# A change to a kernel

A Trainium2 kernel in raw Bass. Each change is traced through the code before it is run; then its result is given, and at the end why.

## The inputs

From the reference program:

~~~python
D_MODEL = 1024
BATCH = 1
SEQ = 512
DEPTH = 2
CHUNK = 64
N_MIXERS = 2
N_A = (DEPTH + 1) // 2
N_B = DEPTH // 2
N_HEADS_A = 16
HEAD_DIM_A = D_MODEL // N_HEADS_A
Q_BLOCK = 128
D_RNN = D_MODEL
N_BLOCKS_B = 8
BLOCK_B = D_RNN // N_BLOCKS_B
CONV_B = 4
LRU_C = 8.0
D_FF = 2816
CONV_F = 3
D_PLE = 256
LN_EPS = 1e-5
ALPHA = (2.0 * DEPTH) ** 0.25
BETA = (8.0 * DEPTH) ** -0.25
kernel_name = "fox_rglru_deepnorm_convffn_hybrid"
~~~

The reference program's inputs, by name, type and shape:

~~~text
x: float32 [1, 512, 1024]
p: float32 [2, 1, 512, 256]
a_w_in: float32 [1, 1024, 3088]
a_b_f: float32 [1, 16]
a_w_out: float32 [1, 1024, 1024]
b_w_in: float32 [1, 1024, 2048]
b_conv_w: float32 [1, 4, 1024]
b_conv_b: float32 [1, 1024]
b_w_a: float32 [1, 8, 128, 128]
b_b_a: float32 [1, 8, 128]
b_w_i: float32 [1, 8, 128, 128]
b_b_i: float32 [1, 8, 128]
b_lam: float32 [1, 1024]
b_w_out: float32 [1, 1024, 1024]
f_w_up: float32 [2, 1024, 5632]
f_conv_w: float32 [2, 3, 5632]
f_conv_b: float32 [2, 5632]
f_w_down: float32 [2, 2816, 1024]
ln1_g: float32 [2, 1024]
ln1_b: float32 [2, 1024]
ln2_g: float32 [2, 1024]
ln2_b: float32 [2, 1024]
ple_w: float32 [2, 256, 1024]
ple_gate_w: float32 [2, 1024, 1024]
ple_gate_b: float32 [2, 1024]
~~~

## The kernel

This version passes the check below. Parts that the changes do not touch are left out, as marked.

~~~python
from contextlib import ExitStack
import concourse.bass as bass
from concourse import mybir
F32 = mybir.dt.float32
F32R = mybir.dt.float32r
BF16 = mybir.dt.bfloat16
ALU = mybir.AluOpType
ACT = mybir.ActivationFunctionType
AX_X = mybir.AxisListType.X
P = 128
SEQ = 512
D_MODEL = 1024
DEPTH = 2
HEADS = 16
HEAD_DIM = D_MODEL // HEADS
D_FF = 2816
D_PLE = 256
CONV_F = 3
CONV_B = 4
LN_EPS = 1e-5
ALPHA = (2.0 * DEPTH) ** 0.25
KT = D_MODEL // P
FT = D_FF // P
PAIRS = HEADS // 2
QT = SEQ // P
UNIT = KT * P
TOGETHER = 5
OUT_TOGETHER = (5, 5)
SHIFT_TILES = 3
SLOTS = 4
TURN_AT = 2
FIRST_AT = (1, 1, 4, 5, 6)
SECOND_AT = (0, 0, 2, 3, 4)
PARTS_AT = 4
GATES_AT = (1, 4)
PLE_AT = (1, 3)
EMB_READ = (0, 3, 5, 6, 7, 8, 8, 8, 8, 8)
MASKED = -3.0e38
LOG1P_TERMS = [1.0 / (2 * n + 1) for n in range(9)]
COLS = {}
def _columns():
    at = 0
    for layer in range(DEPTH):
        for name, n in (("ln1_g", KT), ("ln1_b", KT), ("ln2_g", KT), ("ln2_b", KT), ("gate_b", KT),
                        ("conv", 2 * FT * (CONV_F + 1))):
            COLS[name, layer] = at
            at += n
    for name, n in (("rg_conv", KT * (CONV_B + 1)), ("rg_ba", KT), ("rg_bi", KT), ("rg_lam", KT)):
        COLS[name] = at
        at += n
    return at
N_COLS = _columns()
class Phase:
    def __init__(self, slots, iters, widths, first, filled, lead):
        self.slots, self.iters, self.widths, self.first, self.filled, self.lead = (
            slots, iters, widths, first, filled, lead)
    def unit(self, i, r):
        return i * len(self.slots) + (self.first + r)
    def fills(self, i, r):
        s = self.slots[r]
        return i * self.slots.count(s) + (self.filled[s] + self.slots[:r + 1].count(s))
    def slot_free(self, i, r):
        return i * len(self.slots) + (self.first + r + 1 + SLOTS - self.lead[r])
    def done(self, i, r):
        return i * len(self.slots) + (self.first + r + 1 + SLOTS)
def plan():
# ... lines 67 to 74 left out
    phases, first, last, filled = {}, 0, [-SLOTS] * SLOTS, [0] * SLOTS
    for name, slots, iters, widths in want:
        lead = [SLOTS] * len(slots)
        before, at = list(filled), first
# ... lines 79 to 84 left out
        phases[name] = Phase(slots, iters, (widths * len(slots))[:len(slots)], first, before, lead)
        first = at
    return phases
def hybrid_trunk_kernel(nc, xT, pT, w_square, w_down, w_forget, b_forget, w_lru, columns, outT):
    phases = plan()
    with ExitStack() as ctx:
        def sem(name):
            return ctx.enter_context(nc.semaphore(name))
        start = (nc.sbuf_base + 63) // 64 * 64
        size = 207 * 1024
        ctx.enter_context(nc.sbuf_tensor("arena", [P, size // 4], F32))
        at = [start]
        def place(name, shape, dt, where=None):
            n = 4 if dt != BF16 else 2
            for k in shape[1:]:
                n *= k
            n = (n + 63) // 64 * 64
            where = at if where is None else where
            t = nc.alloc_sbuf_tensor_at(name, shape, dt, offset=where[0])
            where[0] += n
            assert where[0] <= start + size, name
            return t
# ... lines 107 to 133 left out
        p_lo = place("p_lo", [P, 2, SEQ], F32R, a)
        shared = at[0]
        a = [shared]
        h_hi = place("h_hi", [P, FT, SEQ], F32R, a)
        h_lo = place("h_lo", [P, FT, SEQ], F32R, a)
        a = [shared]
        mix_hi = place("mix_hi", [P, KT, SEQ], F32R, a)
        mix_lo = place("mix_lo", [P, KT, SEQ], F32R, a)
        b = list(a)
        q_ext = place("q_ext", [P, 2, SEQ], F32, a)
        k_ext = place("k_ext", [P, 2, SEQ], F32, a)
        v_chan = place("v_chan", [P, SEQ], F32, a)
        v_tok = place("v_tok", [P, QT, P], F32, a)
        tri = QT * (QT + 1) // 2 * P
        probs = place("probs", [P, 2, tri], F32, a)
        probs_t = place("probs_t", [P, tri], F32, a)
        z_chan = place("z_chan", [HEADS, SEQ], F32, a)
        fg = place("fg", [P, 6, QT * HEADS], F32, a)
        up_to = place("up_to", [P, SEQ], F32, a)
        c_rows = place("c_rows", [HEADS, SEQ], F32, a)
        wf = place("wf", [P, KT, HEADS], F32, a)
        bf = place("bf", [HEADS, 1], F32, a)
        stat = place("stat", [P, 2, 12], F32, a)
        a = list(b)
        w_ai = place("w_ai", [P, 2, 2 * P], F32, a)
        conv_x = place("conv_x", [P, 2, SEQ], F32, a)
        half_t = place("half_t", [P, 2, SEQ], F32, a)
        decay = place("decay", [P, 2, SEQ], F32, a)
        drive = place("drive", [P, SEQ], F32, a)
# ... lines 163 to 167 left out
        next_at = shared + 2 * FT * SEQ * 4 - 2 * KT * SEQ * 4
        assert a[0] <= next_at
        a = [b[0] + 4 * 4 * P]
        emb = place("emb", [P, KT, SEQ], F32, a)
        assert a[0] <= next_at
        a = [next_at]
        next_hi = place("next_hi", [P, KT, SEQ], F32R, a)
        next_lo = place("next_lo", [P, KT, SEQ], F32R, a)
        banks = [ctx.enter_context(nc.psum_tensor(f"bank{n}", [P, SEQ], F32)) for n in range(8)]
        c_dram = nc.dram_tensor("forget_rows", (HEADS, SEQ), F32, kind="Internal").ap()
        unit_loaded = [sem(f"unit_loaded{s}") for s in range(SLOTS)]
        unit_split = sem("unit_split")
        unit_used = sem("unit_used")
        x_loaded = [sem(f"x_loaded{n}") for n in range(KT // 2)]
        fg_w_loaded, cols_loaded = sem("fg_w_loaded"), sem("cols_loaded")
        consts_set = sem("consts_set")
        x_hi_ready, x_lo_ready = sem("x_hi_ready"), sem("x_lo_ready")
        mix_hi_ready, mix_lo_ready = sem("mix_hi_ready"), sem("mix_lo_ready")
        fg_done, fg_chan, fg_turned, fg_abs, fg_exp, fg_steps, fg_summed, fg_rows = (
            sem(n) for n in ("fg_done", "fg_chan", "fg_turned", "fg_abs", "fg_exp", "fg_steps", "fg_summed",
                             "fg_rows"))
        fg_stored, row_loaded = sem("fg_stored"), sem("row_loaded")
        q_read, kv_read = sem("q_read"), sem("kv_read")
        vt_done, vt_read = sem("vt_done"), sem("vt_read")
        s_done, max_ready, exp_ready, probs_ready = (sem("s_done"), sem("max_ready"), sem("exp_ready"),
                                                     sem("probs_ready"))
        pt_done, pt_read, pv_done = sem("pt_done"), sem("pt_read"), sem("pv_done")
        o_read = sem("o_read")
        tile_read = {n: sem(f"{n}_read") for n in phases if n not in ("qkv", "rg")}
        part_sum, shift_done, shift_ready, parts_ready, sum_ready, mean_done, var_done, var_ready = (
            sem(n) for n in ("part_sum", "shift_done", "shift_ready", "parts_ready", "sum_ready", "mean_done",
                             "var_done", "var_ready"))
# ... lines 200 to 214 left out
        def tail(widths, r):
            return sum(widths[:r % 3])
        def one(t, m):
            return t[:, m, :] if isinstance(m, int) else t[:, bass.ds(m, 1), :].rearrange("p a n -> p (a n)")
        def next_tiles(r):
            return ((), (0,), (1,), (2, 3))[r]
# ... lines 221 to 251 left out
        def _(pool):
            pool.sem_inc(unit_split, SLOTS)
            pool.memset(waiter[:], 0.0)
            pool.memset(shift_of[:], 1.0 / (SHIFT_TILES * P))
            pool.memset(mean_of[:], 1.0 / D_MODEL)
            pool.memset(less_shift[:], -1.0 / P)
            pool.memset(ident[:], 1.0)
            pool.memset(ident_bf[:], 1.0)
            pool.memset(mask_bf[:], 0.0)
            pool.memset(up_to[:], 1.0)
            pool.drain()
            pool.memset(q_ext[HEAD_DIM:HEAD_DIM + 1, :, :], 1.0)
            pool.drain()
            for m in (ident, ident_bf):
                pool.affine_select(out=m[:], in_=m[:], compare_op=ALU.is_equal, fill=0.0, base=0,
                                   pattern=[[-1, P]], channel_multiplier=1)
            pool.affine_select(out=up_to[:, 0:P], in_=up_to[:, 0:P], compare_op=ALU.is_ge, fill=0.0, base=0,
                               pattern=[[1, P]], channel_multiplier=-1)
            pool.affine_select(out=mask_bf[:], in_=mask_bf[:], compare_op=ALU.is_ge, fill=MASKED, base=0,
                               pattern=[[-1, P]], channel_multiplier=1)
            pool.drain()
            pool.sem_inc(consts_set, 1)
            for ph in phases.values():
                with pool.Fori(0, ph.iters) as i:
                    for r, s in enumerate(ph.slots):
                        w = ph.widths[r]
                        pool.wait_ge(unit_loaded[s], ph.fills(i, r) * 16)
                        pool.wait_ge(unit_used, ph.slot_free(i, r))
                        pool.tensor_tensor(waiter[:], waiter[:], waiter[:], ALU.mult)
                        pool.drain()
                        pool.tensor_scalar(w_hi[:, s, 0:w], stage[:, s, 0:w], 1.0, 0.0, ALU.mult, ALU.add)
                        pool.drain()
                        pool.tensor_tensor(w_lo[:, s, 0:w], stage[:, s, 0:w], w_hi[:, s, 0:w].bitcast(F32),
                                           ALU.subtract).then_inc(unit_split, 1)
        @block.tensor
        def _(pe):
            pe.sem_inc(unit_used, SLOTS)
            def unit_ready(ph, i, r):
                pe.wait_ge(unit_split, ph.done(i, r))
            def three(out, s, c, m_hi, m_lo, first, last):
                pe.matmul(out, w_hi[:, s, c:c + P], m_hi, start=first, stop=False)
                pe.matmul(out, w_hi[:, s, c:c + P], m_lo, start=False, stop=False)
                return pe.matmul(out, w_lo[:, s, c:c + P], m_hi, start=False, stop=last)
            def whole_tile(ph, i, r, bank, hi, lo, beside={}):
                unit_ready(ph, i, r)
                for k in range(KT):
                    if k - 1 in beside:
                        beside[k - 1]()
                    mm = three(banks[bank][:], ph.slots[r], k * P, hi[:, k, :], lo[:, k, :], k == 0, k == KT - 1)
                mm.then_inc(unit_used, 1)
            def norm_shift(n):
                pe.wait_ge(part_sum, n + 1)
                pe.matmul(banks[6][:], shift_of[:], part_total[:], start=True, stop=True).then_inc(shift_done, 1)
            def token_sums(c, src, weights, start, stop):
                for t in range(QT):
                    mm = pe.matmul(banks[6][:, c + t:c + t + 1], src[:, t * P:(t + 1) * P], weights,
                                   start=start and t == 0, stop=stop, skip_group_check=True)
                return mm
            def norm_parts(n, step):
                if step == 0:
                    pe.wait_ge(parts_ready, n + 1)
                    pe.matmul(banks[7][:], mean_of[:], total[:], start=True, stop=False)
                    token_sums(0, shift, less_shift[:], True, False)
                if step == 1:
                    token_sums(0, total, mean_of[:, 0:1], False, False)
                if step == 2:
                    token_sums(QT, squares, mean_of[:, 0:1], False, False)
            def norm_sums(n):
                pe.wait_ge(sum_ready, n + 1)
                pe.matmul(banks[7][:], mean_of[:], x[:, KT - 1, :], start=False, stop=True).then_inc(mean_done, 1)
                token_sums(0, x[:, KT - 1, :], mean_of[:, 0:1], False, True)
                pe.wait_ge(square_done, (n + 1) * KT)
                token_sums(QT, dist[:, (KT - 1) % 2, :], mean_of[:, 0:1], False, True).then_inc(var_done, 1)
            def norm_spread(n):
                for t in range(QT):
                    pe.wait_ge(diag_ready, n * QT + t + 1)
                    mm = pe.matmul(banks[6][:, t * P:(t + 1) * P], mean_of[:], dist[:, 0, t * P:(t + 1) * P],
                                   start=True, stop=True, skip_group_check=True)
                mm.then_inc(spread_done, 1)
# ... lines 331 to 336 left out
            def turn_forget():
                pe.wait_ge(consts_set, 1)
                pe.wait_ge(fg_chan, 1)
                for t in range(QT):
                    mm = pe.transpose(banks[6][:, t * HEADS:(t + 1) * HEADS], z_chan[:, t * P:(t + 1) * P],
                                      ident[0:HEADS, 0:HEADS])
                mm.then_inc(fg_turned, 1)
            def sum_forget():
                pe.wait_ge(fg_steps, 1)
                for t in range(QT):
                    mm = pe.matmul(banks[7][0:HEADS, t * P:SEQ], fg[:, 5, t * HEADS:(t + 1) * HEADS],
                                   up_to[:, 0:SEQ - t * P], start=(t == 0), stop=(t == QT - 1),
                                   skip_group_check=True)
                mm.then_inc(fg_summed, 1)
            qkv = phases["qkv"]
            S_AT = [(3, 384), (4, 0), (3, 0), (2, 0)]
            def project(j, r, bank, beside={}):
                whole_tile(qkv, j, r, bank, x_hi, x_lo, beside)
            def scores(j, h):
                pe.wait_ge(exp_ready, j * 8 + (h * 4))
                if h == 0:
                    pe.wait_ge(q_read, j + 1)
                    pe.wait_ge(kv_read, j * 2 + 2)
                    pe.wait_ge(row_loaded, j * 16 + 16)
                for t in (3, 2, 0, 1):
                    bank, c = S_AT[t]
                    w = (t + 1) * P
                    pe.matmul(banks[bank][:, c:c + w], q_ext[0:HEAD_DIM + 1, h, t * P:(t + 1) * P],
                              k_ext[0:HEAD_DIM + 1, h, 0:w], start=True, stop=False, skip_group_check=True)
                    mm = pe.matmul(banks[bank][:, c + w - P:c + w], ident_bf[:], mask_bf[:], start=False,
                                   stop=True, skip_group_check=True)
                mm.then_inc(s_done, 1)
            PT_AT = [(5, 0), (6, 0), (5, 0), (5, 256)]
            def turn_probs(j, h, step):
                if step == 0:
                    pe.wait_ge(probs_ready, j * 2 + (h + 1))
                pe.wait_ge(pt_read, j * 6 + (h * 3 + max(step, 1)))
                for kt in ((0,), (1,), (2, 3))[step]:
                    bank, c = PT_AT[kt]
                    for t in range(kt, QT):
                        a0 = (t * (t + 1) // 2 + kt) * P
                        mm = pe.transpose(banks[bank][:, c + (t - kt) * P:c + (t - kt + 1) * P],
                                          probs[:, h, a0:a0 + P], ident[:])
                mm.then_inc(pt_done, 1)
            def sum_values(j, h, tiles):
                if h == 0 and tiles[0] == 0:
                    pe.wait_ge(vt_read, j + 1)
                for kt in tiles:
                    w, c0 = (QT - kt) * P, sum(QT - t for t in range(kt)) * P
                    pe.wait_ge(pt_read, j * 6 + (h * 3 + min(kt, 2) + 2))
                    mm = pe.matmul(banks[7][h * HEAD_DIM:(h + 1) * HEAD_DIM, kt * P:SEQ],
                                   v_tok[:, kt, h * HEAD_DIM:(h + 1) * HEAD_DIM], probs_t[:, c0:c0 + w],
                                   start=(kt == 0), stop=(kt == QT - 1), skip_group_check=True)
                if tiles[-1] == QT - 1:
                    mm.then_inc(pv_done, 1)
            def turn_values(j):
                pe.wait_ge(kv_read, j * 2 + 2)
                pe.wait_ge(o_read, j + 1)
                for t in range(QT):
                    mm = pe.transpose(banks[7][:, t * P:(t + 1) * P], v_chan[:, t * P:(t + 1) * P], ident[:])
                mm.then_inc(vt_done, 1)
            def head(j, h, at):
                steps = (lambda: turn_probs(j, h, 0), lambda: turn_probs(j, h, 1),
                         lambda: turn_probs(j, h, 2), lambda: sum_values(j, h, (0, 1)),
                         lambda: sum_values(j, h, (2, 3)))
                beside = {}
                for k, step in zip(at, steps):
                    beside.setdefault(k, []).append(step)
                return {k: (lambda todo=todo: [step() for step in todo]) for k, todo in beside.items()}
            pe.wait_ge(x_lo_ready, KT)
            project(0, 0, 0, {1: turn_forget})
            project(0, 1, 1, {3: sum_forget})
            pe.wait_ge(q_read, 1)
            project(0, 2, 0)
            with pe.Fori(1, PAIRS) as j:
                scores(j - 1, 0)
                pe.wait_ge(kv_read, j * 2)
                project(j, 0, 0, {TURN_AT: lambda: turn_values(j - 1)})
                scores(j - 1, 1)
                project(j, 1, 1, head(j - 1, 0, FIRST_AT))
                pe.wait_ge(q_read, j + 1)
                project(j, 2, 0, head(j - 1, 1, SECOND_AT))
            EARLY_OUT = [(k, r) for r in range(3) for k in range(KT - 1)]
            def early_out(r, beside):
                unit_ready(phases["out0"], 0, r)
                for k, _ in EARLY_OUT[:KT - 1]:
                    if r == 0:
                        pe.wait_ge(mix_lo_ready, k + 1)
                    three(banks[r][:], phases["out0"].slots[r], k * P, mix_hi[:, k, :], mix_lo[:, k, :],
                          k == 0, False)
                    if k in beside:
                        beside[k]()
            scores(PAIRS - 1, 0)
            pe.wait_ge(kv_read, PAIRS * 2)
            early_out(0, {TURN_AT: lambda: turn_values(PAIRS - 1)})
            scores(PAIRS - 1, 1)
            early_out(1, head(PAIRS - 1, 0, FIRST_AT))
            pe.wait_ge(exp_ready, PAIRS * 8)
            early_out(2, head(PAIRS - 1, 1, SECOND_AT))
            def square_phase(name, hi, lo, ready, count, together, wide, between=None, bank_free=None, started=(),
                             beside_last={}):
                ph = phases[name]
# ... lines 439 to 477 left out
            def down_rounds(name, layer, a, b):
                with pe.Fori(a, b) as i:
                    for half in range(2):
                        down_tile(name, layer, i, half)
# ... lines 482 to 519 left out
            def rg_bank_free(r):
                pe.wait_ge((rg_x_read, rg_g_read)[r // 2], KT + 1 + r % 2)
# ... lines 522 to 524 left out
            def rg_gate_products(i, half):
                pe.wait_ge(rg_conv, i * 2 + (half + 1))
                pe.wait_ge(lru_w_loaded[half], (i + 1) * 16)
                pe.wait_ge(rg_sig, i * 2 + (half + 1))
                pe.matmul(banks[4 + half * 2][:], w_ai[:, half, 0:P], conv_x[:, half, :], start=True, stop=True)
                pe.matmul(banks[5 + half * 2][:], w_ai[:, half, P:2 * P], conv_x[:, half, :], start=True,
                          stop=True).then_inc(rg_gates, 1)
            def rg_round(i, first):
                for r in range(4):
# ... lines 534 to 549 left out
        def _(dve):
            def log1p_twice(q, e, den, q2, acc):
                dve.tensor_scalar(den, e, 2.0, None, ALU.add)
                dve.drain()
                dve.reciprocal(q2, den)
                dve.drain()
                dve.tensor_tensor(q, e, q2, ALU.mult)
                dve.drain()
                dve.tensor_tensor(q2, q, q, ALU.mult)
                dve.drain()
                dve.tensor_scalar(acc, q2, LOG1P_TERMS[-1], None, ALU.mult)
                dve.drain()
                for c in LOG1P_TERMS[-2:0:-1]:
                    dve.scalar_tensor_tensor(acc, acc, c, q2, ALU.add, ALU.mult)
                    dve.drain()
                dve.scalar_tensor_tensor(acc, acc, LOG1P_TERMS[0], q, ALU.add, ALU.mult)
                dve.drain()
            def norm_tile(n, m):
                xm = x[:, m, :]
                dve.tensor_tensor(dist[:, m % 2, :], xm, shift[:], ALU.subtract).then_inc(dist_ready, 1)
            def layer_norm(n, layer, g):
                def center(m):
                    dve.tensor_tensor(x[:, m, :], x[:, m, :], banks[7][:], ALU.subtract)
                dve.wait_ge(mean_done, n + 1)
# ... lines 574 to 580 left out
                dve.tensor_tensor(norm_stat[:, QT:2 * QT], banks[6][:, QT:2 * QT], norm_stat[:, 0:QT],
                                  ALU.subtract).then_inc(var_ready, 1)
                center(2)
                dve.wait_ge(dev_ready, n + 1)
# ... lines 585 to 588 left out
                                      float(D_MODEL), ALU.mult, ALU.mult).then_inc(diag_ready, 1)
                center(3)
                dve.drain()
                dve.wait_ge(spread_done, n + 1)
                for m in range(KT + 1):
                    if m < KT:
                        c = COLS[g, layer] + m
                        dve.scalar_tensor_tensor(x[:, m, :], x[:, m, :], cols[:, c:c + 1], banks[6][:],
                                                 ALU.mult, ALU.mult).then_inc(scaled, 1)
                    if m + 4 < KT:
                        center(m + 4)
                    if m > 0:
                        dve.wait_ge(x_hi_ready, (x_round[0] * KT) + m)
                        dve.tensor_tensor(x_lo[:, m - 1, :], x[:, m - 1, :], x_hi[:, m - 1, :].bitcast(F32),
                                          ALU.subtract).then_inc(x_lo_ready, 1)
                    dve.drain()
                x_round[0] += 1
            x_round = [0]
            def residual_phase(name, n, per_round, units):
                ph = phases[name]
                def residual(i, r, add_from, add_to):
                    dve.wait_ge(unit_used, ph.done(i, (r + 1) * units - 1))
                    xm = x[:, bass.ds(i * per_round + r, 1), :].rearrange("p a n -> p (a n)") \
                        if not isinstance(i, int) else x[:, i * per_round + r, :]
                    dve.scalar_tensor_tensor(xm, xm, ALPHA, banks[r][:], ALU.mult,
                                             ALU.add).then_inc(tile_read[name], 1)
                    dve.drain()
                    if add_from is not None:
                        dve.tensor_tensor(add_to, add_from, xm, ALU.add)
                def add_square(m, first):
                    dve.wait_ge(square_done, n * KT + m + 1)
                    if first:
                        dve.tensor_copy(squares[:], dist[:, 0, :])
                    else:
                        dve.tensor_tensor(squares[:], squares[:], dist[:, m % 2, :], ALU.add)
                    dve.drain()
# ... lines 625 to 643 left out
            for m in range(KT):
                dve.wait_ge(x_hi_ready, m + 1)
                dve.tensor_tensor(x_lo[:, m, :], x[:, m, :], x_hi[:, m, :].bitcast(F32),
                                  ALU.subtract).then_inc(x_lo_ready, 1)
            x_round[0] = 1
            dve.wait_ge(fg_done, 1)
            dve.tensor_scalar(z_chan[:], banks[5][0:HEADS, :], bf[:, 0:1], None, ALU.add).then_inc(fg_chan, 1)
            z, e, r0, r1, acc, minus_log = (fg[:, n, :] for n in range(6))
            dve.wait_ge(fg_turned, 1)
# ... lines 653 to 657 left out
            dve.tensor_scalar(z, z, -1.0, 0.0, ALU.mult, ALU.max)
            dve.drain()
            dve.scalar_tensor_tensor(minus_log, acc, 2.0, z, ALU.mult, ALU.add).then_inc(fg_steps, 1)
            lz, le, l0, l1, l2 = (lam4[:, n, :] for n in range(5))
            c = COLS["rg_lam"]
            dve.wait_ge(cols_loaded, 16)
            dve.tensor_scalar(lz, cols[:, c:c + KT], -1.0, None, ALU.mult)
            dve.drain()
            dve.tensor_tensor(le, lz, cols[:, c:c + KT], ALU.max).then_inc(lam_abs, 1)
            def queries(j):
                dve.wait_ge(unit_used, phases["qkv"].done(j, 0))
                dve.wait_ge(s_done, j * 2)
                for h in range(2):
                    dve.tensor_scalar(q_ext[0:HEAD_DIM, h, :], banks[0][h * HEAD_DIM:(h + 1) * HEAD_DIM, :],
                                      HEAD_DIM ** -0.5, None, ALU.mult)
                dve.drain()
                dve.sem_inc(q_read, 1)
            def maxima(j, h):
                dve.wait_ge(s_done, j * 2 + (h + 1))
                for t, (bank, c) in ((3, (2, 0)), (2, (3, 0)), (0, (3, 384)), (1, (4, 0))):
                    mx = dve.tensor_reduce(stat[:, h, t:t + 1], banks[bank][:, c:c + (t + 1) * P], AX_X, ALU.max,
                                           negate=True)
                    mx.then_inc(max_ready, 1)
            def normalise(j, h):
                dve.wait_ge(exp_ready, j * 8 + (h * 4 + 4))
                dve.reciprocal(stat[:, h, 8:12], stat[:, h, 4:8])
                dve.drain()
                for t in range(QT):
                    a0, w = t * (t + 1) // 2 * P, (t + 1) * P
                    nm = dve.tensor_scalar(probs[:, h, a0:a0 + w], probs[:, h, a0:a0 + w],
                                           stat[:, h, 8 + t:9 + t], None, ALU.mult)
                dve.drain()
                dve.sem_inc(probs_ready, 1)
            def mixed(j):
                dve.wait_ge(mix_hi_ready, j + 1)
                lo = mix_lo[:, bass.ds(j, 1), :].rearrange("p a n -> p (a n)")
                hi = mix_hi[:, bass.ds(j, 1), :].rearrange("p a n -> p (a n)")
                dve.tensor_tensor(lo, banks[7][:], hi.bitcast(F32), ALU.subtract)
                dve.drain()
                dve.sem_inc(mix_lo_ready, 1)
                dve.sem_inc(o_read, 1)
            dve.sem_inc(o_read, 1)
            dve.wait_ge(unit_used, phases["qkv"].done(0, 0))
            for h in range(2):
                dve.tensor_scalar(q_ext[0:HEAD_DIM, h, :], banks[0][h * HEAD_DIM:(h + 1) * HEAD_DIM, :],
                                  HEAD_DIM ** -0.5, None, ALU.mult)
            dve.drain()
            dve.sem_inc(q_read, 1)
            dve.wait_ge(lam_exp, 1)
            log1p_twice(l0, le, l1, l1, l2)
            dve.tensor_scalar(lz, lz, 0.0, 4.0, ALU.max, ALU.mult)
            dve.drain()
            dve.scalar_tensor_tensor(lam4[:, 5, :], l2, 8.0, lz, ALU.mult, ALU.add)
            dve.drain()
            dve.tensor_scalar(lz, lam4[:, 5, :], -2.0, None, ALU.mult).then_inc(lam_abs, 1)
            with dve.Fori(1, PAIRS) as j:
                maxima(j - 1, 0)
                normalise(j - 1, 0)
                maxima(j - 1, 1)
                normalise(j - 1, 1)
                queries(j)
                dve.wait_ge(pv_done, j * 2)
                mixed(j - 1)
            maxima(PAIRS - 1, 0)
            normalise(PAIRS - 1, 0)
            maxima(PAIRS - 1, 1)
            normalise(PAIRS - 1, 1)
            mixed(PAIRS - 1)
            def conv_ffn(layer):
                name = f"up{layer}"
# ... lines 728 to 751 left out
            def embed(layer):
                for k in range(2):
                    dve.wait_ge(p_hi_ready, layer * 2 + k + 1)
                    dve.tensor_tensor(p_lo[:, k, :], p_in[:, k, :], p_hi[:, k, :].bitcast(F32),
                                      ALU.subtract).then_inc(p_lo_ready, 1)
            def gate(layer):
                last = layer == DEPTH - 1
                with dve.Fori(0, 2) as i:
                    for r in range(4):
# ... lines 761 to 768 left out
                        if not last:
                            for m in next_tiles(r):
                                dve.wait_ge(x_hi_ready, i * 4 + (x_round[0] * KT + m + 1))
                                dve.tensor_tensor(one(next_lo, i * 4 + m), one(x, i * 4 + m),
                                                  one(next_hi, i * 4 + m).bitcast(F32),
                                                  ALU.subtract).then_inc(x_lo_ready, 1)
                x_round[0] += not last
            def rest_of_layer(layer):
                residual_phase(f"out{layer}", 2 * layer, 4, 1)
                dve.sem_inc(tile_read[f"up{layer}"], 4)
                layer_norm(2 * layer, layer, "ln1_g")
                dve.sem_inc(tile_read[f"down{layer}"], 2)
                conv_ffn(layer)
                embed(layer)
                residual_phase(f"down{layer}", 2 * layer + 1, 2, 3)
                layer_norm(2 * layer + 1, layer, "ln2_g")
                gate(layer)
# ... lines 786 to 791 left out
            def rg_convolve(i, half):
                c = (i * 2 + half) * (CONV_B + 1) + COLS["rg_conv"]
                dve.wait_ge(rg_first, i * 2 + (half + 1))
                for lag in range(1, CONV_B):
                    dve.scalar_tensor_tensor(conv_x[:, half, lag:SEQ], banks[half][:, 0:SEQ - lag],
                                             cols[:, bass.ds(c + (CONV_B - 1 - lag), 1)],
                                             conv_x[:, half, lag:SEQ], ALU.mult, ALU.add)
                    dve.drain()
                dve.sem_inc(rg_x_read, 1)
                dve.sem_inc(rg_conv, 1)
            def rg_input(i, half):
                dve.wait_ge(rg_sig, i * 2 + (half + 3))
                dve.tensor_tensor(gate_i[:, half, :], gate_i[:, half, :], conv_x[:, half, :], ALU.mult)
            def rg_scan(i, half):
                dve.wait_ge(rg_sqrt, i * 2 + (half + 1))
                dve.scalar_tensor_tensor(drive[:], decay[:, half, :], 1.0, half_t[:, half, :], ALU.add, ALU.mult)
                dve.drain()
                dve.tensor_tensor(drive[:], drive[:], gate_i[:, half, :], ALU.mult)
                dve.drain()
                dve.tensor_tensor_scan(state[:, half, :], decay[:, half, :], drive[:], 0.0, ALU.mult, ALU.add)
                dve.drain()
            def rg_output(i, half):
                dve.wait_ge(rg_gelu, i * 2 + (half + 1))
                dve.tensor_tensor(state[:, half, :], state[:, half, :], gelu_g[:, half, :],
                                  ALU.mult).then_inc(rg_y, 1)
            def rg_low(i, half):
                dve.wait_ge(mix_hi_ready, i * 2 + (half + 1 + KT))
                m = i * 2 + half
                dve.tensor_tensor(one(mix_lo, m), state[:, half, :], one(mix_hi, m).bitcast(F32),
                                  ALU.subtract).then_inc(mix_lo_ready, 1)
            with dve.Fori(0, KT // 2) as i:
                for step in (rg_convolve, rg_input, rg_scan, rg_output, rg_low):
# ... lines 824 to 827 left out
        def _(act):
            x_round = [0]
            def norm_squares(n):
                act.wait_ge(shift_done, n + 1)
                act.copy(shift[:], banks[6][:]).then_inc(shift_ready, 1)
                for m in range(KT):
                    act.wait_ge(dist_ready, n * KT + m + 1)
                    act.activation(dist[:, m % 2, :], dist[:, m % 2, :], ACT.Square).then_inc(square_done, 1)
            def layer_norm(n, layer, b, beside=None):
                act.wait_ge(var_ready, n + 1)
                act.activation(norm_stat[:, QT:2 * QT], norm_stat[:, QT:2 * QT], ACT.Sqrt,
# ... lines 839 to 851 left out
            for n in range(KT // 4, KT // 2):
                act.dma_start(x[:, 2 * n:2 * n + 2, :], xT[:, 2 * n:2 * n + 2, :]).then_inc(x_loaded[n], 16)
            act.dma_start(cols[:], columns).then_inc(cols_loaded, 16)
            for m in range(KT):
                if m % 2 == 0:
                    act.wait_ge(x_loaded[m // 2], 16)
                act.copy(x_hi[:, m, :], x[:, m, :]).then_inc(x_hi_ready, 1)
            act.wait_ge(fg_abs, 1)
            act.activation(fg[:, 1, :], fg[:, 1, :], ACT.Exp, scale=-1.0).then_inc(fg_exp, 1)
            act.wait_ge(fg_summed, 1)
            act.copy(c_rows[:], banks[7][0:HEADS, :]).then_inc(fg_rows, 1)
            act.wait_ge(fg_rows, 1)
            act.dma_start(c_dram, c_rows[:]).then_inc(fg_stored, 16)
            act.wait_ge(lam_abs, 1)
            act.activation(lam4[:, 1, :], lam4[:, 1, :], ACT.Exp, scale=-1.0).then_inc(lam_exp, 1)
            act.wait_ge(fg_stored, 16)
            act.wait_ge(cols_loaded, 16)
            def keys(j, scored):
                act.wait_ge(unit_used, phases["qkv"].done(j, 1))
                if scored:
                    act.wait_ge(s_done, j * 2)
                act.dma_start(k_ext[HEAD_DIM:HEAD_DIM + 1, :, :],
                              c_dram.rearrange("(j h) n -> j h n", h=2)[bass.ds(j, 1), :, :]).then_inc(row_loaded, 16)
                for h in range(2):
                    act.copy(k_ext[0:HEAD_DIM, h, :], banks[1][h * HEAD_DIM:(h + 1) * HEAD_DIM, :])
                act.drain()
                act.sem_inc(kv_read, 1)
            def values(j, turned):
                act.wait_ge(unit_used, phases["qkv"].done(j, 2))
                if turned:
                    act.wait_ge(vt_done, j)
                act.copy(v_chan[:], banks[0][:]).then_inc(kv_read, 1)
            def token_values(j):
                act.wait_ge(vt_done, j + 1)
                act.copy(v_tok[:].rearrange("p t c -> p (t c)"), banks[7][:]).then_inc(vt_read, 1)
            def exponentials(j, h, weighed):
                if weighed:
                    act.wait_ge(pt_done, j * 6 - (3 - h * 3))
                for n, (t, (bank, c)) in enumerate(((3, (2, 0)), (2, (3, 0)), (0, (3, 384)), (1, (4, 0)))):
                    act.wait_ge(max_ready, j * 8 + (h * 4 + max(n + 1, 3 if n in (1, 2) else 0)))
                    a0, w = t * (t + 1) // 2 * P, (t + 1) * P
                    act.activation(probs[:, h, a0:a0 + w], banks[bank][:, c:c + w], ACT.Exp,
                                   bias=stat[:, h, t:t + 1], accum_out=stat[:, h, 4 + t:5 + t])
                    act.drain()
                    act.sem_inc(exp_ready, 1)
            def turned_probs(j, h, weighed):
                for step, (bank, a0, w) in enumerate(((5, 0, 512), (6, 512, 384), (5, 896, 384))):
                    act.wait_ge(pt_done, j * 6 + (h * 3 + step + 1))
                    if step == 0 and weighed:
                        act.wait_ge(pv_done, j * 2 + h)
                    act.copy(probs_t[:, a0:a0 + w], banks[bank][:, 0:w]).then_inc(pt_read, 1)
            def outputs(j):
                act.wait_ge(pv_done, j * 2 + 2)
                act.copy(mix_hi[:, bass.ds(j, 1), :].rearrange("p a n -> p (a n)"), banks[7][:])\
                    .then_inc(mix_hi_ready, 1)
            def attend(j, j_next, project_it, first):
                exponentials(j, 0, not first)
                token_values(j)
                exponentials(j, 1, not first)
                turned_probs(j, 0, not first)
                if project_it:
                    keys(j_next, True)
                turned_probs(j, 1, True)
                outputs(j)
                if project_it:
                    values(j_next, True)
# ... lines 918 to 924 left out
            def conv_ffn(layer):
                name = f"up{layer}"
                base = COLS["conv", layer]
                with act.Fori(0, FT // 2) as i:
                    for half in range(2):
                        act.wait_ge(unit_used, phases[name].done(i, half * 2 + 1))
                        act.wait_ge(h_lo_ready, i * 2 + (layer * FT + half + 1))
                        for part in (1, 0):
                            r = half * 2 + part
                            c = (i * 4 + r) * (CONV_F + 1) + base
                            act.activation(tmp[:, r, :], banks[r][:], ACT.Identity, bias=cols[:, bass.ds(c + 3, 1)],
                                           scale=cols[:, bass.ds(c + 2, 1)]).then_inc(conv_first, 1)
                        act.wait_ge(conv_done, i * 4 + (layer * 2 * FT + half * 2 + 1))
                        act.activation(tmp[:, half * 2 + 1, :], tmp[:, half * 2 + 1, :],
# ... lines 939 to 942 left out
            def embedding_input(layer):
                act.wait_ge(unit_used, phases[f"up{layer}"].done(2 * FT // 4 - 1, 3))
                act.wait_ge(h_lo_ready, layer * FT + 2 + FT)
                act.dma_start(p_in[:], pT[layer]).then_inc(p_loaded, 16)
                act.wait_ge(p_loaded, 16 * (layer + 1))
                for k in range(2):
                    act.copy(p_hi[:, k, :], p_in[:, k, :]).then_inc(p_hi_ready, 1)
            def embedding(layer, a, b):
                for m in range(a, b):
                    act.wait_ge(emb_done, layer * KT + m + 1)
                    act.copy(emb[:, m, :], banks[2 + m % 4][:]).then_inc(tile_read[f"ple{layer}"], 1)
            def gate(layer):
                name = f"gate{layer}"
                with act.Fori(0, 2) as i:
                    for r in range(4):
                        act.wait_ge(unit_used, phases[name].done(i, r))
                        act.wait_ge(emb_added, i * 4 + (layer * KT + r + 1))
                        act.activation(tmp[:, r, :], banks[r][:], ACT.Sigmoid,
# ... lines 961 to 968 left out
            def rest_of_layer(layer):
                norm_squares(2 * layer)
                layer_norm(2 * layer, layer, "ln1_b")
                conv_ffn(layer)
                embedding_input(layer)
                norm_squares(2 * layer + 1)
                act.sem_inc(tile_read[f"gate{layer}"], 4)
                layer_norm(2 * layer + 1, layer, "ln2_b",
                           lambda m: embedding(layer, EMB_READ[m + 1], EMB_READ[m + 2]))
                gate(layer)
# ... lines 979 to 983 left out
            def col(c):
                return cols[:, c:c + 1] if isinstance(c, int) else cols[:, bass.ds(c, 1)]
# ... lines 986 to 1021 left out
def _tiles(w):
    k, n = w.shape[0] // P, w.shape[1] // P
    return w.reshape(k, P, n, P).transpose(2, 1, 0, 3).reshape(n, P, k * P)
def _per_channel(v):
    return v.reshape(-1, P).T
def kernel(**inputs):
# ... lines 1028 to 1034 left out
    def rest(layer):
        up = _tiles(g["f_w_up"][layer])
        out = [up[half * FT + j] for j in range(FT) for half in range(2)]
        ple = _tiles(g["ple_w"][layer])
        out += [np.concatenate([ple[4 * n + c] for c in range(4)], axis=1) for n in range(2)]
        return out + list(_tiles(g["ple_gate_w"][layer]))
# ... lines 1041 to 1067 left out
    ins = [nc.dram_tensor(n, a.shape, F32, kind="ExternalInput").ap() for n, a in arrays.items()]
    out = nc.dram_tensor("outT", (KT, P, SEQ), F32, kind="ExternalOutput").ap()
# ... lines 1070 to 1073 left out
~~~

## The check

Each version is built for the chip and then run in the instruction-level simulator with its race detector on. The run must end, and the outputs must be finite and agree with the reference within bounds. A version can fail by a data race, a semaphore race, a deadlock, NaN or inf, wrong values, a read of memory that it has not written, or a refusal by the build. The simulator fills memory that was never written with NaN and refuses most reads of bytes that still belong to an earlier tile.

## Change 1, to the kernel above

~~~diff
--- before.py
+++ after.py
@@ -140,8 +140,10 @@
         mix_hi = place("mix_hi", [P, KT, SEQ], F32R, a)
         mix_lo = place("mix_lo", [P, KT, SEQ], F32R, a)
         b = list(a)
-        q_ext = place("q_ext", [P, 2, SEQ], F32, a)
-        k_ext = place("k_ext", [P, 2, SEQ], F32, a)
+        q_a = place("q_a", [P, 2, SEQ], F32R, a)
+        k_a = place("k_a", [P, 2, SEQ], F32R, a)
+        q_b = place("q_b", [P, 2, SEQ], F32R, a)
+        k_b = place("k_b", [P, 2, SEQ], F32R, a)
         v_chan = place("v_chan", [P, SEQ], F32, a)
         v_tok = place("v_tok", [P, QT, P], F32, a)
         tri = QT * (QT + 1) // 2 * P
@@ -150,7 +152,7 @@
         z_chan = place("z_chan", [HEADS, SEQ], F32, a)
         fg = place("fg", [P, 6, QT * HEADS], F32, a)
         up_to = place("up_to", [P, SEQ], F32, a)
-        c_rows = place("c_rows", [HEADS, SEQ], F32, a)
+        c_rows = place("c_rows", [HEADS, 2, SEQ], F32R, a)
         wf = place("wf", [P, KT, HEADS], F32, a)
         bf = place("bf", [HEADS, 1], F32, a)
         stat = place("stat", [P, 2, 12], F32, a)
@@ -174,7 +176,7 @@
         next_hi = place("next_hi", [P, KT, SEQ], F32R, a)
         next_lo = place("next_lo", [P, KT, SEQ], F32R, a)
         banks = [ctx.enter_context(nc.psum_tensor(f"bank{n}", [P, SEQ], F32)) for n in range(8)]
-        c_dram = nc.dram_tensor("forget_rows", (HEADS, SEQ), F32, kind="Internal").ap()
+        c_dram = nc.dram_tensor("forget_rows", (HEADS, 2, SEQ), F32, kind="Internal").ap()
         unit_loaded = [sem(f"unit_loaded{s}") for s in range(SLOTS)]
         unit_split = sem("unit_split")
         unit_used = sem("unit_used")
@@ -187,7 +189,7 @@
             sem(n) for n in ("fg_done", "fg_chan", "fg_turned", "fg_abs", "fg_exp", "fg_steps", "fg_summed",
                              "fg_rows"))
         fg_stored, row_loaded = sem("fg_stored"), sem("row_loaded")
-        q_read, kv_read = sem("q_read"), sem("kv_read")
+        q_read, q_ready, kv_read, k_ready = sem("q_read"), sem("q_ready"), sem("kv_read"), sem("k_ready")
         vt_done, vt_read = sem("vt_done"), sem("vt_read")
         s_done, max_ready, exp_ready, probs_ready = (sem("s_done"), sem("max_ready"), sem("exp_ready"),
                                                      sem("probs_ready"))
@@ -260,7 +262,7 @@
             pool.memset(mask_bf[:], 0.0)
             pool.memset(up_to[:], 1.0)
             pool.drain()
-            pool.memset(q_ext[HEAD_DIM:HEAD_DIM + 1, :, :], 1.0)
+            pool.memset(q_a[HEAD_DIM:HEAD_DIM + 2, :, :].bitcast(F32), 1.0)
             pool.drain()
             for m in (ident, ident_bf):
                 pool.affine_select(out=m[:], in_=m[:], compare_op=ALU.is_equal, fill=0.0, base=0,
@@ -355,14 +357,16 @@
             def scores(j, h):
                 pe.wait_ge(exp_ready, j * 8 + (h * 4))
                 if h == 0:
-                    pe.wait_ge(q_read, j + 1)
-                    pe.wait_ge(kv_read, j * 2 + 2)
+                    pe.wait_ge(q_ready, j + 1)
+                    pe.wait_ge(k_ready, j + 1)
                     pe.wait_ge(row_loaded, j * 16 + 16)
                 for t in (3, 2, 0, 1):
                     bank, c = S_AT[t]
                     w = (t + 1) * P
-                    pe.matmul(banks[bank][:, c:c + w], q_ext[0:HEAD_DIM + 1, h, t * P:(t + 1) * P],
-                              k_ext[0:HEAD_DIM + 1, h, 0:w], start=True, stop=False, skip_group_check=True)
+                    pe.matmul(banks[bank][:, c:c + w], q_a[0:HEAD_DIM + 2, h, t * P:(t + 1) * P],
+                              k_a[0:HEAD_DIM + 2, h, 0:w], start=True, stop=False, skip_group_check=True)
+                    pe.matmul(banks[bank][:, c:c + w], q_b[:, h, t * P:(t + 1) * P], k_b[:, h, 0:w],
+                              start=False, stop=False, skip_group_check=True)
                     mm = pe.matmul(banks[bank][:, c + w - P:c + w], ident_bf[:], mask_bf[:], start=False,
                                    stop=True, skip_group_check=True)
                 mm.then_inc(s_done, 1)
@@ -595,12 +599,12 @@
                         c = COLS[g, layer] + m
                         dve.scalar_tensor_tensor(x[:, m, :], x[:, m, :], cols[:, c:c + 1], banks[6][:],
                                                  ALU.mult, ALU.mult).then_inc(scaled, 1)
-                    if m + 4 < KT:
-                        center(m + 4)
                     if m > 0:
                         dve.wait_ge(x_hi_ready, (x_round[0] * KT) + m)
                         dve.tensor_tensor(x_lo[:, m - 1, :], x[:, m - 1, :], x_hi[:, m - 1, :].bitcast(F32),
                                           ALU.subtract).then_inc(x_lo_ready, 1)
+                    if m + 4 < KT:
+                        center(m + 4)
                     dve.drain()
                 x_round[0] += 1
             x_round = [0]
@@ -664,14 +668,30 @@
             dve.tensor_scalar(lz, cols[:, c:c + KT], -1.0, None, ALU.mult)
             dve.drain()
             dve.tensor_tensor(le, lz, cols[:, c:c + KT], ALU.max).then_inc(lam_abs, 1)
-            def queries(j):
+            def queries(j, scored):
                 dve.wait_ge(unit_used, phases["qkv"].done(j, 0))
-                dve.wait_ge(s_done, j * 2)
+                if scored:
+                    dve.wait_ge(s_done, j * 2)
                 for h in range(2):
-                    dve.tensor_scalar(q_ext[0:HEAD_DIM, h, :], banks[0][h * HEAD_DIM:(h + 1) * HEAD_DIM, :],
+                    dve.tensor_scalar(q_a[0:HEAD_DIM, h, :], banks[0][h * HEAD_DIM:(h + 1) * HEAD_DIM, :],
                                       HEAD_DIM ** -0.5, None, ALU.mult)
                 dve.drain()
+                for h in range(2):
+                    dve.scalar_tensor_tensor(q_b[0:HEAD_DIM, h, :], banks[0][h * HEAD_DIM:(h + 1) * HEAD_DIM, :],
+                                             HEAD_DIM ** -0.5, q_a[0:HEAD_DIM, h, :].bitcast(F32), ALU.mult,
+                                             ALU.subtract)
+                dve.drain()
                 dve.sem_inc(q_read, 1)
+                dve.tensor_copy(q_b[HEAD_DIM:P, :, :], q_a[0:HEAD_DIM, :, :])
+                dve.drain()
+                dve.sem_inc(q_ready, 1)
+            def keys_low(j):
+                dve.wait_ge(kv_read, j * 2 + 1)
+                for h in range(2):
+                    dve.tensor_tensor(k_b[HEAD_DIM:P, h, :], banks[1][h * HEAD_DIM:(h + 1) * HEAD_DIM, :],
+                                      k_a[0:HEAD_DIM, h, :].bitcast(F32), ALU.subtract)
+                dve.drain()
+                dve.sem_inc(k_ready, 1)
             def maxima(j, h):
                 dve.wait_ge(s_done, j * 2 + (h + 1))
                 for t, (bank, c) in ((3, (2, 0)), (2, (3, 0)), (0, (3, 384)), (1, (4, 0))):
@@ -697,12 +717,13 @@
                 dve.sem_inc(mix_lo_ready, 1)
                 dve.sem_inc(o_read, 1)
             dve.sem_inc(o_read, 1)
-            dve.wait_ge(unit_used, phases["qkv"].done(0, 0))
-            for h in range(2):
-                dve.tensor_scalar(q_ext[0:HEAD_DIM, h, :], banks[0][h * HEAD_DIM:(h + 1) * HEAD_DIM, :],
-                                  HEAD_DIM ** -0.5, None, ALU.mult)
+            queries(0, False)
+            dve.wait_ge(fg_summed, 1)
+            dve.tensor_copy(c_rows[:, 0, :], banks[7][0:HEADS, :])
             dve.drain()
-            dve.sem_inc(q_read, 1)
+            dve.tensor_tensor(c_rows[:, 1, :], banks[7][0:HEADS, :], c_rows[:, 0, :].bitcast(F32),
+                              ALU.subtract).then_inc(fg_rows, 1)
+            keys_low(0)
             dve.wait_ge(lam_exp, 1)
             log1p_twice(l0, le, l1, l1, l2)
             dve.tensor_scalar(lz, lz, 0.0, 4.0, ALU.max, ALU.mult)
@@ -715,7 +736,8 @@
                 normalise(j - 1, 0)
                 maxima(j - 1, 1)
                 normalise(j - 1, 1)
-                queries(j)
+                queries(j, True)
+                keys_low(j)
                 dve.wait_ge(pv_done, j * 2)
                 mixed(j - 1)
             maxima(PAIRS - 1, 0)
@@ -858,10 +880,8 @@
                 act.copy(x_hi[:, m, :], x[:, m, :]).then_inc(x_hi_ready, 1)
             act.wait_ge(fg_abs, 1)
             act.activation(fg[:, 1, :], fg[:, 1, :], ACT.Exp, scale=-1.0).then_inc(fg_exp, 1)
-            act.wait_ge(fg_summed, 1)
-            act.copy(c_rows[:], banks[7][0:HEADS, :]).then_inc(fg_rows, 1)
             act.wait_ge(fg_rows, 1)
-            act.dma_start(c_dram, c_rows[:]).then_inc(fg_stored, 16)
+            act.dma_start(c_dram, c_rows[:].bitcast(F32)).then_inc(fg_stored, 16)
             act.wait_ge(lam_abs, 1)
             act.activation(lam4[:, 1, :], lam4[:, 1, :], ACT.Exp, scale=-1.0).then_inc(lam_exp, 1)
             act.wait_ge(fg_stored, 16)
@@ -870,10 +890,12 @@
                 act.wait_ge(unit_used, phases["qkv"].done(j, 1))
                 if scored:
                     act.wait_ge(s_done, j * 2)
-                act.dma_start(k_ext[HEAD_DIM:HEAD_DIM + 1, :, :],
-                              c_dram.rearrange("(j h) n -> j h n", h=2)[bass.ds(j, 1), :, :]).then_inc(row_loaded, 16)
-                for h in range(2):
-                    act.copy(k_ext[0:HEAD_DIM, h, :], banks[1][h * HEAD_DIM:(h + 1) * HEAD_DIM, :])
+                act.dma_start(k_a[HEAD_DIM:HEAD_DIM + 2, :, :].bitcast(F32),
+                              c_dram.rearrange("(j h) s n -> j s h n", h=2)[bass.ds(j, 1), :, :, :]
+                              .rearrange("a s h n -> (a s) h n")).then_inc(row_loaded, 16)
+                for to in (k_a, k_b):
+                    for h in range(2):
+                        act.copy(to[0:HEAD_DIM, h, :], banks[1][h * HEAD_DIM:(h + 1) * HEAD_DIM, :])
                 act.drain()
                 act.sem_inc(kv_read, 1)
             def values(j, turned):
~~~

### Trace

**Step 1. The hunks, in order.**
- Placement: `q_ext`, `k_ext` (F32) become `q_a`, `k_a`, `q_b`, `k_b` (F32R, [128, 2, 512]). `c_rows` becomes [16, 2, 512] F32R.
- DRAM: `c_dram` becomes (16, 2, 512).
- Semaphores: `q_ready` and `k_ready` are added.
- Pool: the memset of ones covers rows 64 and 65 of `q_a`, through a bitcast.
- PE `scores`: waits on `q_ready` and `k_ready`. One matmul with K=66 plus one with K=128 replace the K=65 one, in banks 2, 3, 4.
- DVE `layer_norm`: `center(m + 4)` moves after the `x_lo` subtraction.
- DVE `queries`: gains `scored`, writes `q_a` and both halves of `q_b`. `keys_low` is new and reads bank 1.
- DVE prologue: `queries(0, False)`, the `c_rows` split from bank 7, and `keys_low(0)`.
- DVE loop: `queries(j, True)`, then `keys_low(j)`.
- ACT: the `c_rows` copy goes; the store is bitcast.
- ACT `keys`: two rows loaded, and both `k_a` and `k_b[0:64]` written.

**Step 2. Space.** The pieces after `b` were 4096+4096+2048+2048+10240+5120+2048+1536+2048+2048+512+64+128 = 36032 bytes. Now there are 8192 more for the operands and 2048 more for `c_rows`: 46272. The start is `shared`+32768, so the end is `shared`+79040. `h_lo` already ends at `shared`+90112 within the arena, so the `place` assertion holds. The attention set crosses `next_at` (`shared`+57344), but no assertion covers that set, and `next_lo` is written in `gate`, after attention.

**Step 3. Is the arithmetic of the split complete?** `q_a` rows 0–63 hold q_hi, rows 64–65 ones; `k_a` rows 64–65 hold the high and low parts of c. The first matmul gives q_hi·k_hi + c. `q_b` is [q_lo; q_hi], and `k_b` is [k_hi; k_lo], since ACT copies bank 1 into `k_b[0:HEAD_DIM]` with F32R rounding and `keys_low` fills 64–127. The second matmul gives q_lo·k_hi + q_hi·k_lo. Only lo·lo is dropped, as `three` does for weights. Signs: q·scale − q_hi and k − k_hi are both right.

**Step 4. PSUM groups.** Issue order is t = 3, 2, 0, 1. In bank 3, t=2 runs start, add, mask; only then does t=0 start at column 384. That start clears the bits of the bank, but not its data, per the Trainium skill's PSUM page, and t=2 adds nothing more. The middle matmul has `start=False` on the columns just written, so it adds. Closed.

**Step 5. Is every byte written before use?** `q_a` rows 64–65: Pool memset, two drains, `consts_set`; PE waits `consts_set` in `turn_forget`, before any `scores`. `q_a[0:64]` and `q_b` precede `q_ready`, each behind a drain. `k_a[0:64]` and `k_b[0:64]` precede `kv_read`, on which `keys_low` waits before raising `k_ready`. `k_a` rows 64–65 are covered by `row_loaded` at 16(j+1). No hole remains.

**Step 6. The `kv_read` count in `keys_low`.** ACT raises it at `keys(j)` to 2j+1 and at `values(j)` to 2j+2. For j=0 the wait is 1, for j=4 it is 9, for j=7 it is 15; only `keys(j)` can bring each value first, since one engine raises both in order.

**Step 7. Can PE overwrite bank 1 while DVE still reads it?** Within iteration j, `project(j, 1, 1)` comes after `scores(j - 1, 0)`, which waits `k_ready` ≥ j; for j=1 that is `keys_low(0)`, for j=7 `keys_low(6)`. The last writer, `early_out(1)`, follows `scores(7, 0)` with `k_ready` ≥ 8. ACT's reads of bank 1 end with a drain before `kv_read`, so ACT and DVE do not meet there either.

**Step 8. Bank 0 and bank 7.** Both DVE reads of bank 0 and a drain precede `q_read`, and `project(j, 2, 0)` waits `q_read`. The new DVE reads of bank 7 follow `fg_summed`. `o_read` is raised earlier, so could `turn_values(0)` write bank 7 too soon? It also waits `kv_read` ≥ 2, reached only after ACT passes `fg_rows`, which the second DVE read raises. Ordered.

**Step 9. Reuse of the operands.** `queries(j, True)` waits `s_done` ≥ 2j, hence both heads of j−1 are done with `q_a` and `q_b`. `keys(j, True)` waits the same before the DMA and copies. DVE's read of `k_a` in `keys_low(j-1)` precedes `k_ready`, hence those scores, hence that wait.

**Step 10. Does the added wait make a cycle?** Prologue: DVE raises `fg_steps` and the first `lam_abs`, then waits `unit_used`; PE reaches `sum_forget` in `project(0, 1, 1)`; DVE raises `fg_rows`; ACT stores, runs the lam Exp, then `keys(0)`. DVE's `keys_low(0)` needs only that. The ACT wait on the second `lam_abs` is not printed, so its place is not guessed at. Middle, j=4: DVE has normalised both heads of 3 before `queries(4)`. ACT reaches `keys(4)` after `turned_probs(3, 0)`, fed by PE's `project(4, 1, 1)`, whose beside steps need `probs_ready` and `pt_read` only. `keys_low(4)` proceeds; PE then takes `q_read` ≥ 5 and finishes head 1; `mixed(3)` follows. At j=7 the pattern is the same. PE's `scores(j, 0)` no longer waits for `values(j)`, but `turn_values` and the loop's `kv_read` ≥ 2j do.

**Step 11. `layer_norm` reordering.** At m=0, `center(4)`; at m=3, `center(7)` after the wait for tile 2. Tile m+4 is scaled four drained trips later. For the tiles of the first norm ACT needs only `scaled`, already raised, so no cycle; the second norm also runs `embedding`, which waits `emb_done`. `center(7)` now follows the third `x_lo_ready`; could PE by then write bank 7? The printed conv reads use banks 0–3 and the embedding 2–5; `square_phase` is partly left out and is not guessed at.

**Step 12. Legality.** `scalar_tensor_tensor` and `tensor_tensor` take one PSUM and one SBUF input; the VectorE rule on start partitions concerns two SBUF inputs. Starts are 0 and 64. The row DMA has destination [2, 2, 512] and a source of s, h, n with one j; merging the size-1 `a` with `s` has strides 2048 and 512, harmless in addresses. Whether the builder accepts the merge, or the bitcast writers of F32R bytes, the Trainium skill does not say. The bits are exact: 1.0 and already rounded `c_rows`.

**Step 13. Weighing.** No printed line gives a fault. The riskiest new access is DVE's read of bank 1 in `keys_low`, closed by `pe.wait_ge(k_ready, j + 1)` ahead of the next write of that bank. What remains is a builder refusal of the merge or bitcast, or an unseen use of bank 7. The forecast is a pass.

Verdict before the run: it passes the check (chance of passing: 77 in 100).

### Result

The version passed the check.

## Why change 1 passed

A near version was refused by the build:

~~~text
AssertionError: memset: ap has dtype dt.float32r, which MEMSET cannot write (the compiler back end fails NEFF generation with NCC_IXCG864, an ISA check); memset a float32 bitcast of the access pattern instead, ap.bitcast(dt.float32), which fills it with the constant's float32 bits (a float32r matmul truncates the low 12 mantissa bits of whatever the tile holds)
  line 1092, in kernel: hybrid_trunk_kernel(nc, *ins, out)
  line 253, in hybrid_trunk_kernel: @block.gpsimd
  line 265, in _: pool.memset(q_a[HEAD_DIM:HEAD_DIM + 2, :, :], 1.0)
~~~

From that version to this one:

~~~diff
--- before.py
+++ after.py
@@ -177,5 +177,5 @@
         next_lo = place("next_lo", [P, KT, SEQ], F32R, a)
         banks = [ctx.enter_context(nc.psum_tensor(f"bank{n}", [P, SEQ], F32)) for n in range(8)]
-        c_dram = nc.dram_tensor("forget_rows", (HEADS, 2, SEQ), F32R, kind="Internal").ap()
+        c_dram = nc.dram_tensor("forget_rows", (HEADS, 2, SEQ), F32, kind="Internal").ap()
         unit_loaded = [sem(f"unit_loaded{s}") for s in range(SLOTS)]
         unit_split = sem("unit_split")
@@ -263,5 +263,5 @@
             pool.memset(up_to[:], 1.0)
             pool.drain()
-            pool.memset(q_a[HEAD_DIM:HEAD_DIM + 2, :, :], 1.0)
+            pool.memset(q_a[HEAD_DIM:HEAD_DIM + 2, :, :].bitcast(F32), 1.0)
             pool.drain()
             for m in (ident, ident_bf):
@@ -882,5 +882,5 @@
             act.activation(fg[:, 1, :], fg[:, 1, :], ACT.Exp, scale=-1.0).then_inc(fg_exp, 1)
             act.wait_ge(fg_rows, 1)
-            act.dma_start(c_dram, c_rows[:]).then_inc(fg_stored, 16)
+            act.dma_start(c_dram, c_rows[:].bitcast(F32)).then_inc(fg_stored, 16)
             act.wait_ge(lam_abs, 1)
             act.activation(lam4[:, 1, :], lam4[:, 1, :], ACT.Exp, scale=-1.0).then_inc(lam_exp, 1)
@@ -891,5 +891,5 @@
                 if scored:
                     act.wait_ge(s_done, j * 2)
-                act.dma_start(k_a[HEAD_DIM:HEAD_DIM + 2, :, :],
+                act.dma_start(k_a[HEAD_DIM:HEAD_DIM + 2, :, :].bitcast(F32),
                               c_dram.rearrange("(j h) s n -> j s h n", h=2)[bass.ds(j, 1), :, :, :]
                               .rearrange("a s h n -> (a s) h n")).then_inc(row_loaded, 16)
~~~

The near version broke at the two rows of ones. `q_a` is now F32R, and Pool must fill rows 64 and 65. The message gives the rule: MEMSET cannot write `float32r`; a float32 bitcast must be filled instead. The passing line `pool.memset(q_a[HEAD_DIM:HEAD_DIM + 2, :, :].bitcast(F32), 1.0)` obeys it; the near version lacked the bitcast there and was refused at that line. In the kernel before the change `q_ext` was plain F32, so no bitcast was needed. The matmul truncates the low 12 mantissa bits, and 1.0 has none set, so the ones stay exact.

The other risks close in the code. `q_b` pairs [q_lo; q_hi] with `k_b` [k_hi; k_lo], so both cross terms are present. `keys_low` reads bank 1 after ACT has drained and raised `kv_read`. The next writer of bank 1 comes after `scores`, which holds `pe.wait_ge(k_ready, j + 1)`. `queries` and `keys` wait for `s_done` of `j * 2` before reusing the operands. `turn_values` reaches bank 7 only after `kv_read`, which ACT raises after `fg_rows`. The pass shows nothing about a chip; that is not run.

The trace in hindsight. Steps 5 and 7 decided it: every operand row has a named writer, and bank 1 is held by `k_ready`. Step 10 is false in "need `probs_ready` and `pt_read` only": `sum_values(3, 0, (0, 1))` also holds `pe.wait_ge(vt_read, j + 1)`, a wait for 4. `token_values(3)` raises it before `turned_probs(3, 0)`, so no cycle follows. The space sums recount to 46272 and 79040. Step 11 rested on left-out lines for "ACT needs only `scaled`" and left bank 7's later users open; step 10 left the second `lam_abs` wait open. The pass settles step 12's doubts: the build takes the bitcast writers and the merge of `a` with `s`. No fault was named.

To carry over. When a matmul operand's tile turns from float32 to float32r, check each instruction that fills it: by the message a memset must go through `.bitcast(F32)`, with a constant that survives the loss of the low 12 mantissa bits.
